# A change to a kernel

A Trainium2 kernel in raw Bass. Each change is traced through the code before it is run; then its result is given, and at the end why.

## The inputs

From the reference program:

~~~python
D_MODEL = 1024
BATCH = 1
SEQ = 512
DEPTH = 2
CHUNK = 64
Q_BLOCK = 128
N_A_LAYERS = DEPTH // 2
N_B_LAYERS = DEPTH - N_A_LAYERS
SSM_GROUP = 16
N_GROUPS = D_MODEL // SSM_GROUP
SSM_STATE = 64
HEAD_DIM = 64
N_HEADS = D_MODEL // HEAD_DIM
D_FF = 2816
CONV_W = 3
EPS = 1e-6
DT_MIN = 1e-3
DT_MAX = 1e-1
N_B_LAYERS_2 = DEPTH // 2
N_A_LAYERS_2 = DEPTH - N_B_LAYERS_2
SSM_EXPAND = 2
SSM_D_INNER = SSM_EXPAND * D_MODEL
SSM_HEAD_DIM = 64
SSM_HEADS = SSM_D_INNER // SSM_HEAD_DIM
SSM_GROUPS = 8
SSM_HEADS_PER_GROUP = SSM_HEADS // SSM_GROUPS
SSM_STATE_2 = 128
SSM_CONV = 4
SSM_CONV_DIM = SSM_D_INNER + 2 * SSM_GROUPS * SSM_STATE_2
SSM_IN_DIM = 2 * SSM_D_INNER + 2 * SSM_GROUPS * SSM_STATE_2 + SSM_HEADS
SSD_CHUNK = CHUNK
DIFF_HEAD_DIM = 64
DIFF_V_DIM = 2 * DIFF_HEAD_DIM
DIFF_HEADS = D_MODEL // DIFF_V_DIM
DIFF_WIDTH = DIFF_HEADS * DIFF_V_DIM
KV_DIM = DIFF_HEADS * 2 * DIFF_HEAD_DIM + DIFF_WIDTH
ALIBI_MAX_EXP = 8.0
EPS_2 = 1e-5
def setup_inputs(seed=0):
    out = dict(first_inputs(seed))
    for name, value in second_inputs(seed + 1).items():
        if name != "x":
            out[name + "_2"] = value
    return out
def setup_inputs(seed=0):
    import zlib
    import numpy as np
    out = dict(_drawn_inputs(seed))
    spreads = {}
    factors = {'a_norm': 4.833,
     'a_lam_re': 8.0,
     'kv_norm': 4.156,
     'k_norm': 8.0,
     'b_norm': 8.0,
     'b_q_norm': 8.0,
     'ffn_conv_b': 3.42,
     'a_conv_b_2': 6.801,
     'a_d_skip_2': 3.691,
     'kv_norm_g_2': 4.271,
     'b_norm_g_2': 4.195,
     'b_lambda_2': 8.0,
     'b_sub_g_2': 7.287}
    for name, (base, spread) in spreads.items():
        noise = np.random.default_rng([zlib.crc32(name.encode()), seed]).standard_normal(out[name].shape)
        drawn = base * np.exp(spread * noise) if base else spread * noise
        out[name] = __import__('jax').numpy.asarray(drawn.astype(out[name].dtype))
    for name, factor in factors.items():
        out[name] = (out[name] * factor).astype(out[name].dtype)
    return out
~~~

## The kernel

This version passes the check below. Parts that the changes do not touch are left out, as marked.

~~~python
import math
from contextlib import ExitStack
import numpy as np
import concourse.bass as bass
from concourse import mybir
P = 128
T = 512
D = 1024
F_FF = 2816
NF = F_FF // P
HALF = NF // 2
G5 = 64
NQ = 8
F32 = mybir.dt.float32
R32 = mybir.dt.float32r
BF16 = mybir.dt.bfloat16
ALU = mybir.AluOpType
ACT = mybir.ActivationFunctionType
AX = mybir.AxisListType
LAMBDA_INIT = 0.8 - 0.6 * math.exp(-0.3)
STAGES = ("s5", "ffn0", "att1", "ffn1", "mamba", "att2")
PARAMS = [
    ("a_norm", 8), ("kv_norm", 8), ("b_norm", 8), ("ffn_norm0", 8), ("ffn_norm1", 8), ("a_d", 8),
    ("k_norm", 1), ("q_norm", 1), ("fcw0", 3 * NF), ("fcw1", 3 * NF), ("fcb0", NF), ("fcb1", NF),
    ("m_norm", 8), ("m_cw", 4 * 32), ("m_cb", 32), ("m_d", 16), ("m_gn", 16), ("m_dtb", 32), ("m_al", 32),
    ("kv2_norm", 8), ("b2_norm", 8), ("sub_g", 1), ("fin", 8), ("lam", 256),
    ("lre", G5), ("lim", G5), ("ldt", G5),
]
PCOL = {}
# ... lines 30 to 33 left out
NPAR = _n
CONSTS = [("ones", 128), ("bd64", 128), ("ident", 128), ("ntri", 128), ("nones", 128), ("upper", 128),
          ("slower", 128), ("nupper", 128), ("low", 128), ("turn", 128), ("mturn", 128), ("count", 64), ("alibi", 512)]
CCOL = {}
# ... lines 38 to 41 left out
NCON = _n
def constants():
# ... lines 44 to 53 left out
    out["turn"], out["mturn"] = turn, -turn
    out["count"] = np.broadcast_to(np.arange(64.0)[None, :], (P, 64))
    k = np.arange(512)[None, :] - 384
    dist = -np.abs(p - k).astype(np.float64)
# ... lines 58 to 61 left out
    def __init__(self, sem):
        self.sem = sem
        self.val = None
class Queues:
    ENG = ("pe", "act", "dve", "pool", "sp")
    def __init__(self, nc, ctx):
        self.nc = nc
        self.q = {e: [] for e in self.ENG}
        self.sem = {e: ctx.enter_context(nc.semaphore(f"done_{e}")) for e in self.ENG if e != "sp"}
        self.ctx = ctx
        self.last = {}
        self.names = 0
        self.dma = {}
    def put(self, eng, fn, waits, inc=True, where=None, table=None):
        tok = Tok(eng) if inc else None
        (self.q[eng] if where is None else where).append((fn, [w for w in waits if w is not None], tok, table))
        if inc:
            self.last[eng] = tok
        return tok
    def dma_sem(self, name):
        self.dma[name] = [self.ctx.enter_context(self.nc.semaphore(name)), 0]
        return name
    def put_dma(self, eng, fn, name, waits, where=None):
        self.dma[name][1] += 16
        tok = Tok(name)
        tok.val = self.dma[name][1]
        (self.q[eng] if where is None else where).append((fn, [w for w in waits if w is not None], name, None))
        return tok
    def marker(self, eng):
        m = []
        self.q[eng].append(m)
        return m
    def flat(self, eng):
        for item in self.q[eng]:
            if isinstance(item, list):
                yield from item
            else:
                yield item
    def number(self):
        for eng in self.ENG:
            n = 0
            for _, _, tok, _ in self.flat(eng):
                if isinstance(tok, Tok):
                    n += 1
                    tok.val = n
    def play(self, eng, e):
        seen = {}
        loaded = None
        for fn, waits, tok, table in self.flat(eng):
            if table == "exp":
                table = "log_exp" if loaded == "log_exp" else "tanh"
            if table is not None and table != loaded:
# ... lines 114 to 129 left out
    def __init__(self, bufs):
        self.bufs = bufs
        self.free = [[] for _ in bufs]
        self.n = 0
    def take(self):
        i = self.n % len(self.bufs)
        assert self.n < len(self.bufs) or self.free[i], "taken again before its release was queued"
        self.n += 1
        waits = self.free[i]
        self.free[i] = []
        return self.bufs[i], waits, self.free[i]
def parted(slots, *sizes):
    out, a = [], 0
    for n in sizes:
        r = Slots(slots.bufs[a:a + n])
        r.free = slots.free[a:a + n]
        out.append(r)
        a += n
    return out
def rejoin(slots, *parts):
    slots.free = [f for r in parts for f in r.free]
    slots.n = len(slots.bufs) if all(slots.free) else 0
def interleave(*gens):
    gens = list(gens)
    while gens:
        for g in list(gens):
            if next(g, "end") == "end":
                gens.remove(g)
def blend(*pairs):
    rest = [[g, 0, n] for g, n in pairs]
    while rest:
        p = min(rest, key=lambda x: (x[1] + 0.5) / x[2])
        p[1] += 1
        if next(p[0], "end") == "end":
            rest.remove(p)
def build_program(nc, d, stages=STAGES):
    ctx = ExitStack()
    units = []
    with ctx:
        Q = Queues(nc, ctx)
        def V(fn, *w):
            return Q.put("dve", fn, w)
        def A(fn, *w, table=None):
            return Q.put("act", fn, w, table=table)
        def G(fn, *w):
            return Q.put("pool", fn, w)
        def PE(fn, *w, inc=False):
            return Q.put("pe", fn, w, inc=inc)
        def sb(c, name, shape, dt=F32):
            return c.enter_context(nc.sbuf_tensor(name, shape, dt))
# ... lines 180 to 184 left out
        RAW, NH, LA = 5, 3, 2
# ... lines 186 to 189 left out
        bank = Slots([ctx.enter_context(nc.psum_tensor(f"bank{i}", [P, T], F32)) for i in range(8)])
        def pc(name, i=0, n=1, rows=P):
            o = PCOL[name][0]
            return par[0:rows, o + i:o + i + n]
        def cc(name):
            o, n = CCOL[name]
            return con[:, o:o + n]
# ... lines 197 to 228 left out
        def pieces(kts):
            return [(0, kts)] if kts <= 8 else [(0, (kts + 1) // 2), ((kts + 1) // 2, kts)]
# ... lines 231 to 247 left out
        def xin(tx):
            return lambda k: (xh[:, k, :], xl[:, k, :], tx[k])
        def split(k, src, waits, xw, hi=None, lo=None):
            H = xh[:, k, :] if hi is None else hi
            L = xl[:, k, :] if lo is None else lo
            a = A(lambda e: e.activation(H, src, ACT.Copy), *waits, *xw)
            v = V(lambda e: e.tensor_tensor(L, src, H.bitcast(F32), ALU.subtract), a, *xw)
            return [a, v]
        xrel = [[] for _ in range(8)]
        def xuse(t):
            for k in range(8):
                xrel[k][:] = [t]
        def rsqrt_start(b, tb, bf, n, eps):
# ... lines 261 to 264 left out
            t2 = A(lambda e: e.activation(y[:, :], v[:, :], ACT.Ln), t1, *w2, table="log_exp")
            t3 = A(lambda e: e.activation(y[:, :], y[:, :], ACT.Exp, scale=-0.5), t2, table="log_exp")
            def finish():
                s, w3, f3 = tmp.take()
                t4 = V(lambda e: e.scalar_tensor_tensor(out=s[:, :], in0=y[:, :], scalar=-0.5, in1=y[:, :],
                                                        op0=ALU.mult, op1=ALU.mult), t3, *w3)
                t5 = V(lambda e: e.tensor_tensor(s[:, :], s[:, :], v[:, :], ALU.mult), t4)
                f1.append(t5)
                t6 = V(lambda e: e.scalar_tensor_tensor(out=y[:, :], in0=s[:, :], scalar=1.5, in1=y[:, :],
                                                        op0=ALU.add, op1=ALU.mult), t5)
                f3.append(t6)
                return y, t6, f2
            return finish
        def rsqrt(b, tb, bf, n, eps):
            return rsqrt_start(b, tb, bf, n, eps)()
        def square_sum(srcs, lhs, ring=None):
            b, bw, bf = (ring or bank).take()
            for i, (src, ts) in enumerate(srcs):
                q, w, f = tmp.take()
                ta = A(lambda e, q=q, src=src: e.activation(q[:, :], src, ACT.Square), *ts, *w)
                t = PE(lambda e, q=q, i=i: e.matmul(b[:, :], lhs, q[:, :], start=(i == 0),
                                                    stop=(i == len(srcs) - 1)),
                       ta, ld, *(bw if i == 0 else []), inc=True)
                f.append(t)
            return b, t, bf
        rs_keep = sb(ctx, "rs_keep", [P, T])
        rs_free = []
        def rms(eps, th, src=None):
            src = h if src is None else src
            b, t, bf = square_sum([(src[:, k, :], th[k]) for k in range(8)], cc("ones"))
            y, ty, yf = rsqrt(b, t, bf, D, eps)
            t = V(lambda e: e.tensor_copy(rs_keep[:, :], y[:, :]), ty, *rs_free)
            rs_free.clear()
            yf.append(t)
            return t
        def normed(trs, gname, src=None, out=None):
            src = h if src is None else src
            tx = []
            for k in range(8):
                s, w, f = tmp.take()
                t = V(lambda e, k=k, s=s: e.scalar_tensor_tensor(
                    out=s[:, :], in0=src[:, k, :], scalar=pc(gname, k), in1=rs_keep[:, :],
                    op0=ALU.mult, op1=ALU.mult), trs, *w)
                rs_free.append(t)
                if out is None:
                    ts = split(k, s[:, :], [t], xrel[k])
                    f.extend(ts)
                    tx.append(ts)
                else:
                    out(k, s, t, f)
            return tx
        def add_h(m, b, t, bf, th):
            t2 = V(lambda e: e.tensor_tensor(h[:, m, :], h[:, m, :], b[:, :], ALU.add), t, *th[m])
            bf.append(t2)
            return [t2]
        def barrier():
            return [Q.last[e] for e in ("pe", "act", "dve", "pool") if e in Q.last]
        def s5(th_in):
            c5 = ExitStack()
            with c5:
                NC, W = 64, NQ
# ... lines 326 to 337 left out
                def ring(name, shape, n):
                    r = Slots([sb(c5, f"{name}{i}", shape) for i in range(n)])
                    for f in r.free:
                        f.extend(t0)
                    return r
                BTs = ring("BT", [P, W, P], 2)
# ... lines 344 to 356 left out
                S = lambda i: sm[:, i, :]
                st = {}
                last = [ld]
                def v(fn, *ws):
                    last[0] = V(fn, last[0], *ws)
                    return last[0]
                def a(fn, *ws, table=None):
                    last[0] = A(fn, last[0], *ws, table=table)
                    return last[0]
                def tt(o, x, y, op):
                    return v(lambda e: e.tensor_tensor(o, x, y, op))
                def cmul(o, x, y, t1, t2):
                    tt(o[0], x[0], y[0], ALU.mult)
                    tt(t1, x[1], y[1], ALU.mult)
                    tt(o[1], x[0], y[1], ALU.mult)
                    tt(t2, x[1], y[0], ALU.mult)
                    tt(o[0], o[0], t1, ALU.subtract)
                    tt(o[1], o[1], t2, ALU.add)
# ... lines 375 to 378 left out
                MAGIC = 12582912.0
                TP = 2.0 * math.pi
# ... lines 381 to 383 left out
                def prep():
                    lre, lim, ldt = pc("lre", 0, w), pc("lim", 0, w), pc("ldt", 0, w)
                    last[0] = A(lambda e: e.activation(S(0), ldt, ACT.Exp), ld, *t0, table="log_exp")
                    tt(S(1), lre, S(0), ALU.mult)
                    tt(S(2), lim, S(0), ALU.mult)
                    a(lambda e: e.activation(S(3), S(1), ACT.Exp), table="log_exp")
                    a(lambda e: e.activation(S(6), S(1), ACT.Exp, scale=8.0), table="log_exp")
                    v(lambda e: e.tensor_scalar(S(10), S(2), 1.0 / TP, None, ALU.mult))
                    v(lambda e: e.tensor_scalar(S(10), S(10), MAGIC, -MAGIC, ALU.add, ALU.add))
# ... lines 393 to 408 left out
                    for k in (1, 2, 4):
                        def view(z, i, n):
                            return pw[:, z, :, i:i + n]
                        def bc(z, i, n):
                            return pw[:, z, :, i:i + 1].broadcast_to([P, w, n])
                        cmul((view(0, k + 1, k), view(1, k + 1, k)), (view(0, 1, k), view(1, 1, k)),
                             (bc(0, k, k), bc(1, k, k)), cb_[:, 0, :, 0:k], cb_[:, 1, :, 0:k])
# ... lines 416 to 430 left out
                    t1, t2 = (Bp[:, 4 * i:4 * i + 4, :].rearrange("p a b -> p (a b)")
                              .rearrange("p (g k) -> p g k", k=8) for i in range(2))
                    b8 = lambda i: S(i).unsqueeze(2).broadcast_to([P, w, 8])
                    cmul((cb_[:, 0], cb_[:, 1]), (pw[:, 0, :, 0:8], pw[:, 1, :, 0:8]), (b8(11), b8(12)), t1, t2)
                    st["prep"] = last[0]
# ... lines 436 to 450 left out
                def mats(q):
# ... lines 452 to 455 left out
                    K = kk[:, q % 2]
                    l = [st["prep"]]
                    def vv(fn, *ws):
                        l[0] = V(fn, l[0], *ws)
                        return l[0]
                    def stack(dst, top, bot):
                        vv(lambda e: e.tensor_scalar(dst[0:64], top[0][0:64], top[1], None, ALU.mult))
                        vv(lambda e: e.tensor_scalar(dst[64:128], bot[0][64:128], bot[1], None, ALU.mult))
                    def combine(out, n, i1, i2, *ws):
                        sh = [P, W, n, 16]
                        scr = hv(Bs, n)
                        vv(lambda e: e.tensor_tensor(out, K[:, 0, :, 0:n].unsqueeze(3).broadcast_to(sh),
                                                     bcin[:, i1].unsqueeze(2).broadcast_to(sh), ALU.mult), tb, *ws)
                        vv(lambda e: e.tensor_tensor(scr, K[:, 1, :, 0:n].unsqueeze(3).broadcast_to(sh),
                                                     bcin[:, i2].unsqueeze(2).broadcast_to(sh), ALU.mult),
                           tz)
                        vv(lambda e: e.tensor_tensor(out, out, scr, ALU.add))
                    def hv(t, n):
                        return t[:, :, 0:n * 16].rearrange("p g (k h) -> p g k h", h=16)
# ... lines 475 to 526 left out
                def load_u(q):
                    U, w1, fU = Us.take()
                    src = d["ud"][q * P:(q + 1) * P, :].rearrange("(g h) (s c) -> s h g c", h=16, s=8)
                    for s in range(8):
                        tu = Q.put_dma("sp", lambda e, s=s: e.dma_start(
                            U[s * 16:(s + 1) * 16, :, :], src[7 - s]), f"ul{q % 3}", [st[("ud", q)], *w1])
                    st[("U", q)] = U, tu, fU
                def scan(q):
# ... lines 535 to 540 left out
                    def vv(fn, *ws):
                        l[0] = V(fn, l[0], *ws)
                        return l[0]
                    rsc, w9, f9 = wk.take()
                    vv(lambda e: e.tensor_tensor(rsc[:, :, :], tau[:, gs].unsqueeze(2).broadcast_to([P, W, NC]),
                                                 cc("count")[:, 0:NC].unsqueeze(1).broadcast_to([P, W, NC]),
                                                 ALU.mult), *w9)
                    vv(lambda e: e.tensor_scalar(rc_, rsc[:, :, :], MAGIC, -MAGIC, ALU.add, ALU.add), *w2)
                    vv(lambda e: e.tensor_tensor(rsc[:, :, :], rsc[:, :, :], rc_, ALU.subtract))
                    t1 = A(lambda e: e.activation(rs_, rsc[:, :, :], ACT.Sin, scale=6.283185), l[0], table="sin")
                    t2 = A(lambda e: e.activation(rc_, rsc[:, :, :], ACT.Abs, scale=6.283185), l[0])
                    vv(lambda e: e.tensor_scalar(rc_, rc_, -1.0, math.pi / 2, ALU.mult, ALU.add), t2)
                    t3 = A(lambda e: e.activation(rc_, rc_, ACT.Sin), l[0], table="sin")
# ... lines 554 to 575 left out
                    Ss, w5, f5 = wk.take()
                    vv(lambda e: e.tensor_copy(rho[:, :, :], S(6)[:, gs].unsqueeze(2).broadcast_to([P, W, NC])),
                       *st.get("rho", []))
                    vv(lambda e: e.memset(rho[:, :, 0:1], 0.0))
# ... lines 580 to 619 left out
                def post(m):
# ... lines 621 to 626 left out
                    yield
                    t = V(lambda e: e.scalar_tensor_tensor(out=y[:, :], in0=u[:, :], scalar=pc("a_d", m),
                                                           in1=y[:, :], op0=ALU.mult, op1=ALU.add), ty, tu)
                    f2.append(t)
                    t = A(lambda e: e.activation(y[:, :], y[:, :], ACT.Gelu_apprx_tanh), t, table="gelu")
                    ts = split(m, y[:, :], [t], xrel[m])
                    f1.extend(ts)
                    txy.append(ts)
                    yield
                def ahead():
                    yield from prep()
                    yield from mats(0)
                    yield from mats(1)
# ... lines 640 to 662 left out
                for m in range(8):
                    bv_, tv, fv = group("a_w_glu", m, 8, xin(txy))
                    bg, tg, fg = group("a_w_glu", 8 + m, 8, xin(txy))
                    s, sw, sf = tmp.take()
                    ta = A(lambda e, s=s, bg=bg: e.activation(s[:, :], bg[:, :], ACT.Sigmoid), tg, *sw,
                           table="sigmoid")
                    fg.append(ta)
                    t1 = V(lambda e, s=s, bv_=bv_: e.tensor_tensor(s[:, :], s[:, :], bv_[:, :], ALU.mult), ta, tv)
                    fv.append(t1)
                    t1 = V(lambda e, s=s, m=m: e.tensor_tensor(s[:, :], s[:, :], xp[:, m, :], ALU.add), t1)
# ... lines 673 to 679 left out
        def ffn(layer, th):
            cf = ExitStack()
            with cf:
# ... lines 683 to 688 left out
                for f in act.free:
                    f.extend(t0)
                for f in gt.free:
                    f.extend(t0)
                tx = normed(rms(1e-6, th), f"ffn_norm{layer}")
                cw, cbn = f"fcw{layer}", f"fcb{layer}"
                for half in range(2):
                    xa = []
                    for f in range(half * HALF, (half + 1) * HALF):
# ... lines 698 to 703 left out
                        t2 = V(lambda e, g=g, r=raw_, f=f: e.tensor_scalar(
                            g[:, :], r[:, :], pc(cw, 2 * NF + f), pc(cbn, f), ALU.mult, ALU.add), t1, ld, *w2)
                        t3 = V(lambda e, g=g, r=raw_, f=f: e.scalar_tensor_tensor(
                            out=g[:, 1:T], in0=r[:, 0:T - 1], scalar=pc(cw, NF + f), in1=g[:, 1:T],
                            op0=ALU.mult, op1=ALU.add), t2)
                        t4 = V(lambda e, g=g, r=raw_, f=f: e.scalar_tensor_tensor(
                            out=g[:, 2:T], in0=r[:, 0:T - 2], scalar=pc(cw, f), in1=g[:, 2:T],
                            op0=ALU.mult, op1=ALU.add), t3)
                        f1.append(t4)
# ... lines 713 to 716 left out
                        ts = split(0, g[:, :], [t6], w3, H, L)
                        f2.extend(ts)
                        xa.append((H, L, ts, f3))
                    for m in range(8):
# ... lines 721 to 753 left out
        def att1(th):
            ca = ExitStack()
            with ca:
# ... lines 757 to 765 left out
                tmk = V(lambda e: e.tensor_scalar(mkb[:, :], cc("ntri"), 1e30, None, ALU.mult), ld)
                def head_norm(dst, m, b, t, bf, gname, scale):
                    t1 = A(lambda e: e.activation(dst[:, m, :], b[:, :], ACT.Copy), t, *t0)
                    bf.append(t1)
                    b2, t2, f2 = square_sum([(dst[:, m, :], [t1])], cc("bd64"))
                    y, t3, yf = rsqrt(b2, t2, f2, 64, 1e-6)
                    t4 = V(lambda e: e.scalar_tensor_tensor(out=dst[:, m, :], in0=dst[:, m, :],
                                                            scalar=pc(gname), in1=y[:, :],
                                                            op0=ALU.mult, op1=ALU.mult), t3)
                    yf.append(t4)
                    if scale:
                        t4 = V(lambda e: e.tensor_scalar(dst[:, m, :], dst[:, m, :], scale, None, ALU.mult), t4)
                    return t4
                trs = rms(1e-6, th)
# ... lines 780 to 792 left out
                PL = {0: (0, 0), 1: (1, 0), 3: (1, 384), 2: (2, 0)}
                OF = {0: 0, 1: 512, 3: 896, 2: 1024}
                N = {j: T - P * j for j in range(4)}
                sps, wws = Slots(spb), Slots(wwb)
                for s_ in (sps, wws):
                    for f in s_.free:
                        f.extend(t0)
                txo = []
                st = {}
                def scores(hd):
# ... lines 803 to 817 left out
                    for bi, (o, n) in enumerate(((0, 512), (512, 512), (1024, 256))):
# ... lines 819 to 821 left out
                        t1 = A(lambda e, s=s, b=b, n=n: e.activation(s[:, 0:n], b[:, 0:n], ACT.Abs), t, *sw)
                        t2 = A(lambda e, s=s, n=n: e.activation(s[:, 0:n], s[:, 0:n], ACT.Exp, scale=-1.0), t1, table="log_exp")
                        t3 = A(lambda e, s=s, n=n: e.activation(s[:, 0:n], s[:, 0:n], ACT.Ln, bias=1.0), t2, table="log_exp")
                        t4 = V(lambda e, s=s, n=n, b=b, sv=sv: e.scalar_tensor_tensor(
                            out=sv, in0=b[:, 0:n], scalar=0.0, in1=s[:, 0:n], op0=ALU.max, op1=ALU.add),
# ... lines 827 to 829 left out
                def sums(hd):
                    bs, sp, f, tg = st[hd]
                    for i in range(4):
                        bi, o = PL[i]
                        b = bs[bi][0]
                        for j in range(i, 4):
                            L = cc("ntri") if j == i else cc("nones")
# ... lines 837 to 843 left out
                    for bi, (o, n) in enumerate(((0, 512), (512, 512), (1024, 256))):
                        b, _, bf = bs[bi]
                        t1 = A(lambda e, b=b, n=n, o=o: e.activation(ww[:, o:o + n], b[:, 0:n], ACT.Exp), t, *w, table="log_exp")
                        bf.append(t1)
                    st[hd] = (ww, f2, [t1])
# ... lines 849 to 879 left out
        def mamba(th):
            cm = ExitStack()
            with cm:
# ... lines 883 to 892 left out
                aneg = sb(cm, "aneg", [P, 32])
                bias = sb(cm, "mbias", [P, 10, 32])
                acsT = sb(cm, "acsT", [32, T])
                t0 = barrier()
                E_, cbS, bcS, uS = Slots(Eb), Slots(cbs), Slots(bcT), Slots(list(range(8)))
                for s_ in (E_, cbS, bcS, uS):
                    for f in s_.free:
                        f.extend(t0)
                gS = Slots([0, 1])
                for f in gS.free:
                    f.extend(t0)
                half = par[:, PCOL["m_cw"][0]:PCOL["m_cb"][0] + 32]
                tcw = V(lambda e: e.tensor_scalar(half, half, 0.5, None, ALU.mult), ld)
                tx = normed(rms(1e-5, th), "m_norm")
                bk, bm, br, by = parted(bank, 3, 2, 1, 2)
                WH, WL, w1, w2, wf = weights(("a_w_in_2", "N32", 6144, 0, 8), 256)
                b, bw, bf = bk.take()
                for tb in range(4):
                    for k in range(8):
                        for n, (X, W) in enumerate(((xh, WH), (xl, WH), (xh, WL))):
                            t = PE(lambda e, tb=tb, k=k, n=n, X=X, W=W, b=b: e.matmul(
                                b[:, tb * 32:(tb + 1) * 32], X[:, k, tb * P:(tb + 1) * P],
                                W[:, k * 32:(k + 1) * 32], start=(tb == 0 and k == 0 and n == 0),
                                stop=(k == 7 and n == 2), skip_group_check=True),
                                w1, w2, *tx[k], *(bw if tb == 0 and k == 0 and n == 0 else []),
                                inc=(k == 7 and n == 2))
                wf.append(t)
                s, sw, sf = tmp.take()
                xb = s[:, 0:128].rearrange("p (t h) -> p t h", t=4)
                xe = s[:, 128:256].rearrange("p (t h) -> p t h", t=4)
                t = V(lambda e, b=b: e.tensor_tensor(xb, b[:, 0:128].rearrange("p (t h) -> p t h", t=4),
                                                pc("m_dtb", 0, 32).unsqueeze(1).broadcast_to([P, 4, 32]),
                                                ALU.add), t, ld, *sw)
                bf.append(t)
                t = A(lambda e: e.activation(xe, xb, ACT.Abs), t)
                t = A(lambda e: e.activation(xe, xe, ACT.Exp, scale=-1.0), t, table="log_exp")
                t = A(lambda e: e.activation(xe, xe, ACT.Ln, bias=1.0), t, table="log_exp")
                t = V(lambda e: e.scalar_tensor_tensor(out=dtk[:, :, :], in0=xb, scalar=0.0, in1=xe,
                                                       op0=ALU.max, op1=ALU.add), t, *t0)
                sf.append(t)
                tdt = t
                t = A(lambda e: e.activation(aneg[:, :], pc("m_al", 0, 32), ACT.Exp), ld, *t0, table="log_exp")
                t = V(lambda e: e.scalar_tensor_tensor(
                    out=adt[:, :, :], in0=dtk[:, :, :], scalar=-1.0,
                    in1=aneg[:, :].unsqueeze(1).broadcast_to([P, 4, 32]), op0=ALU.mult, op1=ALU.mult), t, tdt)
                tadt = t
                OFF = {}
                n = 4
                for j in range(4):
                    for i in range(j + 1, 4):
                        OFF[(j, i)] = n
                        n += 1
                b, bw, bf = bk.take()
                first = True
                for j in range(4):
                    t = PE(lambda e, j=j, b=b, first=first: e.matmul(
                        b[:, j * 32:(j + 1) * 32], cc("nupper"), adt[:, j, :], start=first, stop=True,
                        skip_group_check=True), tadt, *(bw if first else []), inc=True)
                    first = False
                for (j, i), n in OFF.items():
                    mids = list(range(j + 1, i))
                    t = PE(lambda e, j=j, n=n, mids=mids, b=b: e.matmul(
                        b[:, n * 32:(n + 1) * 32], cc("slower"), adt[:, j, :], start=False, stop=not mids,
                        skip_group_check=True), inc=True)
                    for m_ in mids:
                        t = PE(lambda e, n=n, m_=m_, mids=mids, b=b: e.matmul(
                            b[:, n * 32:(n + 1) * 32], cc("ones"), adt[:, m_, :], start=False,
                            stop=(m_ == mids[-1]), skip_group_check=True), inc=True)
                tbias = A(lambda e, b=b: e.activation(bias[:, :, :], b[:, 0:320].rearrange("p (n h) -> p n h", h=32),
                                                 ACT.Copy), t, *t0)
                bf.append(tbias)
                b, bw, bf = bk.take()
                for j in range(4):
                    t = PE(lambda e, j=j, b=b: e.matmul(
                        b[0:32, j * P:(j + 1) * P], adt[:, j, :], cc("upper"), start=(j == 0), stop=True,
                        skip_group_check=True), tadt, *(bw if j == 0 else []), inc=(j == 3))
                tacs = A(lambda e, b=b: e.activation(acsT[:, :], b[0:32, :], ACT.Copy), t, *t0)
                bf.append(tacs)
                def conv(ch, b, t, bf, dst, wdst):
                    t2 = V(lambda e: e.tensor_scalar(dst, b[:, :], pc("m_cw", 3 * 32 + ch), pc("m_cb", ch),
                                                     ALU.mult, ALU.add), t, tcw, *wdst)
                    for j in range(1, 4):
                        t2 = V(lambda e, j=j: e.scalar_tensor_tensor(
                            out=dst[:, j:T], in0=b[:, 0:T - j], scalar=pc("m_cw", (3 - j) * 32 + ch),
                            in1=dst[:, j:T], op0=ALU.mult, op1=ALU.add), t2)
                    bf.append(t2)
                    def finish():
                        r, w1, f1 = tmp.take()
                        ta = A(lambda e: e.activation(r[:, :], dst, ACT.Tanh), t2, *w1, table="tanh")
                        tb = V(lambda e: e.scalar_tensor_tensor(out=dst, in0=r[:, :], scalar=1.0, in1=dst,
                                                                op0=ALU.add, op1=ALU.mult), ta)
                        f1.append(tb)
                        return tb
                    return finish
                gst = {}
                def dense_g(g):
                    def conv_later(tile, ch, dst, wdst):
                        b, t, bf = group("a_w_in_2", tile, 8, xin(tx), ring=bk)
                        return lambda: conv(ch, b, t, bf, dst, wdst)
                    Bt, w1, fB = bcS.take()
                    cB = conv_later(32 + g, 16 + g, Bt[:, :], w1)
                    yield
                    Ct, w2, fC = bcS.take()
                    fin_b = cB()
                    cC = conv_later(40 + g, 24 + g, Ct[:, :], w2)
                    yield
                    gi, gw, gf = gS.take()
                    X, XT, Z = xs[gi], xt[gi], zs[gi]
                    tX = []
                    tB = fin_b()
                    fin_c = cC()
                    c0 = conv_later(16 + 2 * g, 2 * g, X[:, 0, :], gw)
                    yield
                    tC = fin_c()
                    fin_0 = c0()
                    c1 = conv_later(17 + 2 * g, 2 * g + 1, X[:, 1, :], gw)
                    yield
                    tX.append(fin_0())
                    fin_1 = c1()
                    zb = [group("a_w_in_2", 2 * g, 8, xin(tx), ring=bk)]
                    cb, w3, fcb = cbS.take()
                    tcb = []
                    pieces_ = [[(j, j, j * P) for j in range(4)],
                               [(0, 1, 0), (0, 2, P), (0, 3, 2 * P)],
                               [(1, 2, 0), (1, 3, P), (2, 3, 2 * P)]]
                    for pi, pcs in enumerate(pieces_):
                        bb, bw, bbf = bm.take()
                        runs = []
                        for j, i_, o in pcs:
                            if pi and runs and runs[-1][0] == j:
                                runs[-1][2] += 1
                            else:
                                runs.append([j, i_, 1, o])
                        for n, (j, i_, cnt, o) in enumerate(runs):
                            t = PE(lambda e, j=j, i_=i_, cnt=cnt, o=o, n=n, bb=bb: e.matmul(
                                bb[:, o:o + cnt * P], Bt[:, j * P:(j + 1) * P],
                                Ct[:, i_ * P:(i_ + cnt) * P], start=(n == 0), stop=True,
                                skip_group_check=True), tB, tC, *(bw if n == 0 else []),
                                inc=(n == len(runs) - 1))
                        n0 = (0, 4, 7)[pi]
                        n1 = (4, 7, 10)[pi]
                        tc = A(lambda e, bb=bb, n0=n0, n1=n1: e.activation(
                            cb[:, n0:n1, :], bb[:, 0:(n1 - n0) * P].rearrange("p (n c) -> p n c", c=P),
                            ACT.Copy), t, *w3)
                        bbf.append(tc)
                        tcb.append(tc)
                    fB.append(t)
                    fC.append(t)
                    yield
                    tXT = []
                    tZ = []
                    def token_major(i):
                        bb, bw, bbf = bm.take()
                        for tb in range(4):
                            tp = PE(lambda e, tb=tb: e.transpose(
                                bb[:, tb * P:(tb + 1) * P], X[:, i, tb * P:(tb + 1) * P], cc("ident")),
                                tX[i], *(bw if tb == 0 else []), inc=(tb == 3))
                        def scaled():
                            for hh in range(2):
                                hd = 4 * g + 2 * i + hh
                                t2 = V(lambda e, hh=hh, hd=hd: e.tensor_tensor(
                                    XT[:, :, (2 * i + hh) * 64:(2 * i + hh + 1) * 64],
                                    bb[:, :].rearrange("p (t c) -> p t c", t=4)[:, :, hh * 64:(hh + 1) * 64],
                                    dtk[:, :, hd:hd + 1].broadcast_to([P, 4, 64]), ALU.mult), tp, tdt, *gw)
                            bbf.append(t2)
                            tXT.append(t2)
                        return scaled
                    def gate(i):
                        b, t, bf = zb[i]
                        r, w1, f1 = tmp.take()
                        t1 = A(lambda e: e.activation(r[:, :], b[:, :], ACT.Tanh, scale=0.5), t, *w1,
                               table="tanh")
                        t2 = V(lambda e: e.scalar_tensor_tensor(
                            out=Z[:, i, :], in0=r[:, :], scalar=1.0, in1=b[:, :], op0=ALU.add, op1=ALU.mult),
                            t1, *gw)
                        bf.append(t2)
                        f1.append(t2)
                        tZ.append(t2)
                    gate(0)
                    tX.append(fin_1())
                    zb.append(group("a_w_in_2", 2 * g + 1, 8, xin(tx), ring=bk))
                    if g == 7:
                        xuse(zb[1][1])
                    sc0 = token_major(0)
                    yield
                    sc0()
                    token_major(1)()
                    gate(1)
                    gst[g] = (X, XT, Z, cb, tX, tXT, tZ, tcb, fcb, gf)
                    yield
                txu = {}
                est = {}
                def spread(hd):
                    rb, rw, rf = br.take()
                    t = PE(lambda e: e.matmul(
                        rb[:, :], con[0:32, CCOL["ident"][0] + hd:CCOL["ident"][0] + hd + 1]
                        .broadcast_to([32, P]), acsT[:, :], start=True, stop=True),
                        ld, tacs, *rw, inc=True)
                    est[hd] = rb, t, rf
                def decay(hd):
                    rb, t, rf = est[hd]
                    E, ew, ef = E_.take()
                    R = rb[:, :].rearrange("p (i c) -> p i c", i=4)
                    for j in range(4):
                        V(lambda e, j=j: e.scalar_tensor_tensor(
                            out=E[:, j, :], in0=R[:, j, :], scalar=bias[:, j, hd:hd + 1], in1=cc("low"),
                            op0=ALU.add, op1=ALU.add), t, tbias, *ew)
                    for n0, cnt, i0 in ((4, 3, 1), (7, 2, 2), (9, 1, 3)):
                        t1 = V(lambda e, n0=n0, cnt=cnt, i0=i0: e.tensor_tensor(
                            E[:, n0:n0 + cnt, :], R[:, i0:i0 + cnt, :],
                            bias[:, n0:n0 + cnt, hd:hd + 1].broadcast_to([P, cnt, P]), ALU.add),
                            t, tbias, *ew)
                    rf.append(t1)
                    t2 = A(lambda e: e.activation(E[:, :, :], E[:, :, :], ACT.Exp), t1, table="exp")
                    est[hd] = (E, t2, ef)
                def ssd(g):
                    X, XT, Z, cb, tX, tXT, tZ, tcb, fcb, gf = gst[g]
                    us, ybs, ty = [], {}, {}
                    def update(i):
                        yb, yf = ybs[i]
                        t6 = V(lambda e: e.scalar_tensor_tensor(
                            out=X[:, i, :], in0=X[:, i, :], scalar=pc("m_d", 2 * g + i), in1=yb[:, :],
                            op0=ALU.mult, op1=ALU.add), ty[i], tX[i])
                        yf.append(t6)
                        us.append(V(lambda e: e.scalar_tensor_tensor(
                            out=X[:, i, :], in0=X[:, i, :], scalar=0.5, in1=Z[:, i, :], op0=ALU.mult,
                            op1=ALU.mult), t6, tZ[i]))
                    for r in range(4):
                        hd = 4 * g + r
                        if hd < 31:
                            decay(hd + 1)
                        if r == 2:
                            update(0)
                        yield
                        E, t2, ef = est[hd]
                        t4 = V(lambda e, E=E: e.tensor_tensor(E[:, :, :], E[:, :, :], cb[:, :, :], ALU.mult),
                               t2, *tcb)
                        if r % 2 == 0:
                            yb, yw, yf = by.take()
                        ybs[r // 2] = yb, yf
                        ro_ = slice(64 * (r % 2), 64 * (r % 2) + 64)
                        for j in range(4):
                            for (o, cnt, n0) in ((j, 1, j), (j + 1, 3 - j, OFF.get((j, j + 1)))):
                                if cnt == 0:
                                    continue
                                t5 = PE(lambda e, j=j, o=o, cnt=cnt, n0=n0, yb=yb, E=E, r=r, ro_=ro_: e.matmul(
                                    yb[ro_, o * P:(o + cnt) * P], XT[:, j, r * 64:(r + 1) * 64],
                                    E[:, n0:n0 + cnt, :].rearrange("p n c -> p (n c)"),
                                    start=(j == 0 and o == 0), stop=(j == min(o + cnt - 1, 3)),
                                    skip_group_check=True), t4, tXT[r // 2],
                                    *(yw if j == 0 and o == 0 and r % 2 == 0 else []), inc=(j == 3))
                        ef.append(t5)
                        ty[r // 2] = t5
                        if hd < 30:
                            spread(hd + 2)
                        yield
                    update(1)
                    fcb.append(t4)
                    sq, w1, f1 = tmp.take()
                    sq2, w2, f2 = tmp.take()
                    t = V(lambda e: e.tensor_tensor(sq[:, :], X[:, 0, :], X[:, 0, :], ALU.mult), us[0], *w1)
                    ta = A(lambda e: e.activation(sq2[:, :], X[:, 1, :], ACT.Square), us[1], *w2)
                    t = V(lambda e: e.tensor_tensor(sq[:, :], sq[:, :], sq2[:, :], ALU.add), t, ta)
                    f2.append(t)
                    yield
                    b, bw, bf = by.take()
                    t = PE(lambda e: e.matmul(b[:, :], cc("ones"), sq[:, :], start=True, stop=True), t, ld, *bw,
                           inc=True)
                    f1.append(t)
                    yield
                    newton = rsqrt_start(b, t, bf, 256, 1e-5)
                    yield
                    y, ty, yf = newton()
                    for i in range(2):
                        t8 = V(lambda e, i=i, y=y, g=g: e.scalar_tensor_tensor(
                            out=X[:, i, :], in0=X[:, i, :], scalar=pc("m_gn", 2 * g + i), in1=y[:, :],
                            op0=ALU.mult, op1=ALU.mult), ty)
                        kslot, uw, uf = uS.take()
                        ts = split(0, X[:, i, :], [t8], uw, uh[:, kslot, :], ul[:, kslot, :])
                        gf.extend(ts)
                        txu[2 * g + i] = (uh[:, kslot, :], ul[:, kslot, :], ts, uf)
                    yf.append(t8)
                    gf.append(t5)
                    yield
                def out_part(q, ms):
                    late = None
                    for m in ms:
                        if late:
                            th[late[0]] = add_h(*late, th)
                        b, t, bf = group("a_w_out_2", m, 4, lambda k: txu[4 * q + k][:3], k0=4 * q, ring=bk)
                        if m == 7:
                            for k in range(4):
                                txu[4 * q + k][3].append(t)
                        late = m, b, t, bf
                        yield
                    th[late[0]] = add_h(*late, th)
                    yield
                interleave(dense_g(0))
                spread(0)
                decay(0)
                spread(1)
                for g in range(8):
                    q = g // 2 - 1
                    blend((ssd(g), 13), *([(dense_g(g + 1), 7)] if g < 7 else []),
                          *([(out_part(q, range(4 * (g % 2), 4 * (g % 2) + 4)), 5)] if q >= 0 else []))
                interleave(out_part(3, range(8)))
                rejoin(bank, bk, bm, br, by)
                return th
        def att2(th):
            ca = ExitStack()
            with ca:
                kT = sb(ca, "k2T", [P, 8, T])
                qT = sb(ca, "q2T", [P, 8, T])
                Vt = sb(ca, "V2t", [P, 4, D])
                oB = qT
                Sb = Slots([sb(ca, f"S{i}", [P, 2, T]) for i in range(2)])
                wb = Slots([sb(ca, f"w2_{i}", [P, T]) for i in range(2)])
                wT = Slots([sb(ca, f"wT{i}", [P, 10, P]) for i in range(1)])
                gS2 = Slots([sb(ca, f"gate2_{i}", [P, T]) for i in range(2)])
                small = sb(ca, "small2", [P, 16, 8])
# ... lines 1213 to 1215 left out
                for s_ in (Sb, wb, wT, sml, gS2):
                    for f in s_.free:
                        f.extend(t0)
                s, sw, sf = tmp.take()
                ll = pc("lam", 0, 256).rearrange("p (a b c) -> p a b c", a=2, b=2)
                pr = s[:, 0:128].rearrange("p (a c) -> p a c", a=2)
                t = V(lambda e: e.tensor_tensor(pr, ll[:, :, 0, :], ll[:, :, 1, :], ALU.mult), ld, *sw)
                t = V(lambda e: e.tensor_reduce(lam[:, 0:2], pr, AX.X, ALU.add), t, *t0)
                sf.append(t)
                t = A(lambda e: e.activation(lam[:, 2:4], lam[:, 0:2], ACT.Exp), t, table="log_exp")
                t = V(lambda e: e.tensor_tensor(lam[:, 4:5], lam[:, 3:4], lam[:, 2:3], ALU.subtract), t)
                tlam = V(lambda e: e.tensor_scalar(lam[:, 5:6], lam[:, 4:5], -LAMBDA_INIT, None, ALU.add), t)
                tsub = V(lambda e: e.tensor_scalar(lam[:, 6:7], pc("sub_g"), 1.0 - LAMBDA_INIT, None, ALU.mult),
                         *t0, ld)
                trs = rms(1e-5, th)
# ... lines 1231 to 1240 left out
                for m in range(8):
                    b, t, bf = group("b_w_in_2", m, 8, xin(tx))
                    t1 = A(lambda e, b=b, m=m: e.activation(qT[:, m, :], b[:, :], ACT.Copy, scale=0.125), t, *t0)
                    bf.append(t1)
                    tq.append(t1)
                og = {}
                gates = {}
                def gate(hd):
                    b, t, bf = group("b_w_in_2", 8 + hd, 8, xin(tx))
                    s, sw, sf = gS2.take()
                    t4 = A(lambda e, s=s, b=b: e.activation(s[:, :], b[:, :], ACT.Silu), t, *sw, table="silu")
                    bf.append(t4)
                    gates[hd] = (s, t4, sf)
                    if hd == 7:
                        xuse(t)
                    yield
                BL = {}
# ... lines 1258 to 1262 left out
                def heads(hd):
# ... lines 1264 to 1266 left out
                    for i in range(4):
# ... lines 1268 to 1283 left out
                        for c in range(2):
                            t2 = A(lambda e, sv=sv, S_=S_, nk=nk, c=c: e.activation(
                                S_[:, c, 0:nk], S_[:, c, 0:nk], ACT.Exp, bias=sv[:, c:c + 1],
                                accum_out=sv[:, 2 + c:3 + c]), t1, table="log_exp")
                        t3 = V(lambda e, sv=sv: e.reciprocal(sv[:, 4:6], sv[:, 2:4]), t2)
# ... lines 1289 to 1358 left out
            def store(k, s, t, f):
                f.append(Q.put_dma("sp", lambda e: e.dma_start(ov[:, k, :], s[:, :]), f"out{k}", [t]))
# ... lines 1361 to 1367 left out
        def _(e):
            Q.play("pe", e)
        @block.scalar
        def _(e):
            Q.play("act", e)
        @block.vector
        def _(e):
            Q.play("dve", e)
        @block.gpsimd
        def _(e):
            Q.play("pool", e)
        @block.sync
        def _(e):
            Q.play("sp", e)
            for name in (*(f"out{k}" for k in range(8)), "ud0", "ud1", "kd0", "kd1", "kdz", "yd0", "yd1"):
                if name in Q.dma:
                    e.wait_ge(Q.dma[name][0], Q.dma[name][1])
    return units
def _pack(inputs):
    f = {n: np.asarray(a) for n, a in inputs.items()}
    def cols(v):
        return np.ascontiguousarray(np.reshape(v, (-1, P)).T)
    def rep(v):
        return np.broadcast_to(np.reshape(v, (1, -1)), (P, np.size(v)))
    pp = {
        "a_norm": cols(f["a_norm"]), "kv_norm": cols(f["kv_norm"]), "b_norm": cols(f["b_norm"]),
        "ffn_norm0": cols(f["ffn_norm"][0]), "ffn_norm1": cols(f["ffn_norm"][1]), "a_d": cols(f["a_d"]),
        "k_norm": np.tile(f["k_norm"].reshape(64, 1), (2, 1)), "q_norm": np.tile(f["b_q_norm"].reshape(64, 1), (2, 1)),
        "fcw0": cols(f["ffn_conv_w"][0]), "fcw1": cols(f["ffn_conv_w"][1]),
        "fcb0": cols(f["ffn_conv_b"][0]), "fcb1": cols(f["ffn_conv_b"][1]),
        "m_norm": cols(f["a_norm_g_2"]), "m_cw": cols(f["a_conv_w_2"]), "m_cb": cols(f["a_conv_b_2"]),
        "m_d": cols(np.repeat(f["a_d_skip_2"].reshape(-1), 64)), "m_gn": cols(f["a_gate_norm_g_2"]),
        "m_dtb": rep(f["a_dt_bias_2"]), "m_al": rep(f["a_a_log_2"]),
        "kv2_norm": cols(f["kv_norm_g_2"]), "b2_norm": cols(f["b_norm_g_2"]), "sub_g": cols(f["b_sub_g_2"]),
        "fin": cols(f["final_norm_g_2"]), "lam": rep(f["b_lambda_2"]),
        "lre": np.tile(f["a_lam_re"][0].T, (2, 1)), "lim": np.tile(f["a_lam_im"][0].T, (2, 1)),
# ... lines 1404 to 1406 left out
    b = [np.tile(np.transpose(f[n][0], (1, 0, 2)), (2, 1, 1)) for n in ("a_b_re", "a_b_im")]
    c = [np.tile(np.transpose(f[n][0], (2, 0, 1)), (2, 1, 1)) for n in ("a_c_re", "a_c_im")]
# ... lines 1409 to 1431 left out
def total_weights(stages):
    n = {"s5": 3 * D * D, "ffn0": 3 * D * F_FF, "ffn1": 3 * D * F_FF, "att1": 4 * D * D,
         "mamba": D * 6176 + 2 * D * D, "att2": 5 * D * D}
    return sum(n[s] for s in stages)
def make(nc, stages=STAGES):
    d = {}
    for name, shape in (("w", [total_weights(stages)]), ("par", [P, NPAR]), ("con", [P, NCON]),
# ... lines 1439 to 1444 left out
        d[name] = nc.dram_tensor("d_" + name, shape, F32, kind="ExternalInput").ap()
    if stages[0] == "s5":
        for name, shape in (("ud", [D, T]), ("yd", [D, T]), ("kd", [16, G5, 240])):
            d[name] = nc.dram_tensor("d_" + name, shape, F32, kind="Internal").ap()
    d["out"] = nc.dram_tensor("d_out", [D, T], F32, kind="ExternalOutput").ap()
    return build_program(nc, d, stages)
def arrays_for(inputs, units, stages=STAGES):
    par, bc5, xn, xp = _pack(inputs)
    a = {"w": _weights(inputs, units), "par": par, "con": constants()}
    if stages[0] == "s5":
        a.update(bc5=bc5, xp=xp)
    else:
        a.update(xn=xn)
    return {"d_" + n: v for n, v in a.items()}
def kernel(**inputs):
    import concourse.bacc as _bacc
    from concourse.bass_utils import run_bass_kernel_spmd as _run
    nc = _bacc.Bacc("TRN2", target_bir_lowering=False, num_devices=1)
    units = make(nc)
    r = _run(nc, [arrays_for(inputs, units)], core_ids=[0])
    return np.ascontiguousarray(np.asarray(r.results[0]["d_out"]).T)[None]
~~~

## The check

Each version is built for the chip and then run in the instruction-level simulator with its race detector on. The run must end, and the outputs must be finite and agree with the reference within bounds. A version can fail by a data race, a semaphore race, a deadlock, NaN or inf, wrong values, a read of memory that it has not written, or a refusal by the build. The simulator fills memory that was never written with NaN and refuses most reads of bytes that still belong to an earlier tile.

## Change 1, to the kernel above

~~~diff
--- before.py
+++ after.py
@@ -969,8 +969,8 @@
                 tacs = A(lambda e, b=b: e.activation(acsT[:, :], b[0:32, :], ACT.Copy), t, *t0)
                 bf.append(tacs)
                 def conv(ch, b, t, bf, dst, wdst):
-                    t2 = V(lambda e: e.tensor_scalar(dst, b[:, :], pc("m_cw", 3 * 32 + ch), pc("m_cb", ch),
-                                                     ALU.mult, ALU.add), t, tcw, *wdst)
+                    t2 = A(lambda e: e.activation(dst, b[:, :], ACT.Identity, scale=pc("m_cw", 3 * 32 + ch),
+                                                  bias=pc("m_cb", ch)), t, tcw, *wdst)
                     for j in range(1, 4):
                         t2 = V(lambda e, j=j: e.scalar_tensor_tensor(
                             out=dst[:, j:T], in0=b[:, 0:T - j], scalar=pc("m_cw", (3 - j) * 32 + ch),
@@ -1094,17 +1094,17 @@
                     E, ew, ef = E_.take()
                     R = rb[:, :].rearrange("p (i c) -> p i c", i=4)
                     for j in range(4):
-                        V(lambda e, j=j: e.scalar_tensor_tensor(
+                        t1 = V(lambda e, j=j: e.scalar_tensor_tensor(
                             out=E[:, j, :], in0=R[:, j, :], scalar=bias[:, j, hd:hd + 1], in1=cc("low"),
                             op0=ALU.add, op1=ALU.add), t, tbias, *ew)
                     for n0, cnt, i0 in ((4, 3, 1), (7, 2, 2), (9, 1, 3)):
-                        t1 = V(lambda e, n0=n0, cnt=cnt, i0=i0: e.tensor_tensor(
-                            E[:, n0:n0 + cnt, :], R[:, i0:i0 + cnt, :],
-                            bias[:, n0:n0 + cnt, hd:hd + 1].broadcast_to([P, cnt, P]), ALU.add),
-                            t, tbias, *ew)
-                    rf.append(t1)
-                    t2 = A(lambda e: e.activation(E[:, :, :], E[:, :, :], ACT.Exp), t1, table="exp")
-                    est[hd] = (E, t2, ef)
+                        for i in range(cnt):
+                            ta = A(lambda e, n=n0 + i, i=i0 + i: e.activation(
+                                E[:, n, :], R[:, i, :], ACT.Exp, bias=bias[:, n, hd:hd + 1]),
+                                t, tbias, *ew, table="exp")
+                    rf.extend([t1, ta])
+                    ta = A(lambda e: e.activation(E[:, 0:4, :], E[:, 0:4, :], ACT.Exp), t1, table="exp")
+                    est[hd] = (E, [ta], ef)
                 def ssd(g):
                     X, XT, Z, cb, tX, tXT, tZ, tcb, fcb, gf = gst[g]
                     us, ybs, ty = [], {}, {}
@@ -1126,7 +1126,9 @@
                         yield
                         E, t2, ef = est[hd]
                         t4 = V(lambda e, E=E: e.tensor_tensor(E[:, :, :], E[:, :, :], cb[:, :, :], ALU.mult),
-                               t2, *tcb)
+                               *t2, *tcb)
+                        if hd < 30:
+                            spread(hd + 2)
                         if r % 2 == 0:
                             yb, yw, yf = by.take()
                         ybs[r // 2] = yb, yf
@@ -1143,8 +1145,6 @@
                                     *(yw if j == 0 and o == 0 and r % 2 == 0 else []), inc=(j == 3))
                         ef.append(t5)
                         ty[r // 2] = t5
-                        if hd < 30:
-                            spread(hd + 2)
                         yield
                     update(1)
                     fcb.append(t4)
~~~

### Trace

1. The hunks, in order.
- `conv`: the first tap moves from `V(... tensor_scalar ...)` to `A(... activation(dst, b[:, :], ACT.Identity, scale=..., bias=...))`. It touches the `bk` PSUM bank, `dst` (a `bcT` or `xs` slot) and `par` columns `m_cw` and `m_cb`.
- `decay`, diagonal: the four DVE writes of `E[:, j, :]` now bind `t1`.
- `decay`, off-diagonal: three DVE adds become six ACT `Exp` calls with a per-partition bias, reading the `br` bank and writing `E[:, 4..9, :]`.
- `decay`, end: `rf.extend([t1, ta])`. The in-place `Exp` covers only `E[:, 0:4, :]`. `est[hd]` now holds a list.
- `ssd`: `*t2` replaces `t2`, and `spread(hd + 2)` moves from after the y matmuls to before `by.take()`.

2. `conv` values. The old form was `b*w + c`. ScalarE computes `func(scale * in + bias)`, so Identity gives the same value. Both operands are `[P, 1]` F32 columns of `par`, and `dst` is F32 in SBUF. By the Trainium skill's ScalarE page, scale and bias may be per-partition pointers and PSUM may be the source, so the operands are legal. The call names no table. That page lists identity among the filler functions present in every set, so whichever set `play` has loaded serves it. The load lines of `play` are left out.

3. `conv` ordering. Is `par` halved before ACT reads it? `half` covers `m_cw` through 32 columns of `m_cb` and is written by `tcw`, a DVE token; the ACT call waits on `t, tcw, *wdst`. The DVE taps j=1..3 then wait on `t2`. The j=1 tap waits on ACT, which follows `t` and `tcw`, so its reads of `b` and `m_cw` are ordered transitively. ACT and DVE never read this bank together, because j=1 needs the first result. `bf.append(t2)` records the j=3 DVE token, which is after the ACT read.

4. Is the old content of `dst` released for a write from a new engine? For X slots `wdst` is `gw`, fed by `gf.extend(ts)` (the ACT and DVE reads of X in `split`) and `gf.append(t5)` (a PE token later than the transposes of X). The DVE updates of X come before `t8`, which `ts` waits on. For Bt and Ct the release is `fB.append(t)` and `fC.append(t)`, the last score matmul. First trips carry `t0 = barrier()`. The write is ordered.

5. Off-diagonal indices. `(4,3,1)`: n=4,5,6 with R blocks 1,2,3. `(7,2,2)`: n=7,8 with blocks 2,3. `(9,1,3)`: n=9 with block 3. These equal the old slices, and `OFF` assigns (0,1..3)=4..6, (1,2..3)=7,8, (2,3)=9. The value was exp(R + bias) and stays exp(R + bias). The diagonals keep `low` and get their own Exp. All ten blocks are exponentiated exactly once. The lambda defaults bind `n` and `i`, while `E`, `R` and `hd` are local to the call.

6. Are the new ACT writes ordered against the earlier use of the E slot? Each waits on `t, tbias, *ew`. `ew` holds `t5`, the last y matmul of the slot's former head, which itself waited on `t4`. First use has `t0`. `bias` was written by `tbias`, which is in the waits. The diagonal Exp waits on `t1`, the j=3 DVE op; DVE runs its instructions in FIFO order and the count covers j=0..2.

7. Does `t4` see all of E? It waits on `*t2` = the final `ta`. The six off-diagonal Exps precede it on ACT, a strict FIFO by the skill, and each increments `done_act` because `A` has `inc` true. A wait for the last count includes them. The list is unpacked, and no other printed line reads it as a single token.

8. `br` bank release. At `rf.extend([t1, ta])`, `ta` is the last off-diagonal Exp, the last ACT read of R, since the diagonal Exp is bound later and reads only E. `t1` is the last DVE read of R. The next `spread` therefore waits for both readers.

9. The moved `spread`. `br` has one bank. Head 0, r=0: before the loop `spread(0)`, `decay(0)`, `spread(1)`; then `decay(1)` fills `rf`, then `spread(2)` takes it, so the `take` assertion holds. Middle hd=15: `decay(16)`, then `spread(17)`. hd=29: `decay(30)`, `spread(31)`. hd=30: `decay(31)`, no spread. hd=31: neither.
Can PE block itself? `spread(hd+2)` now stands ahead of the y matmuls of hd and waits on `decay(hd+1)`. That needs `spread(hd+1)` and the E slot's release. With a single E slot the assertion in `take` would already fire at `decay(1)`, and otherwise any release waited for has been queued earlier. Every token waited on is queued before its waiter, so no cycle forms. `spread` uses a `br` bank, never the `by` bank of the y group, so the accumulation flags of `yb` are untouched.

10. New concurrency on the R bank. The DVE diagonals and ACT off-diagonals both wait only on `t`, `tbias` and `*ew`, and read the same bank and all four quadrants. Nothing orders these two streams. Is that a failure? Both are reads, so no byte can change between them, and a data race needs a write. The PSUM page does warn that ScalarE-read with VectorE-read on one bank × quadrant raises `PSUM_COLLISION` on silicon. Whether the simulator flags read against read is not shown by any printed line. This stays open as the one real risk and would be outcome B.

11. SBUF neighbours of that overlap: ACT writes `E[:, 4:10]` while DVE writes `E[:, 0:4]`, which are disjoint bytes. No new buffer is allocated, so space does not change. The Exps carry `table="exp"`, which `play` maps to `log_exp` or `tanh`, and the skill places tanh in `exp_and_others`.

12. Weighing. Values, indices, slot releases and queue order all close. The riskiest new access is the ACT read of `R[:, i, :]` beside the DVE read. Against the next PE write it is closed by `rf.extend([t1, ta])`; against the DVE read it is read beside read, harmless to data but a bank collision on hardware. The forecast is a pass, with a bank conflict as the alternative.

Verdict before the run: it passes the check (chance of passing: 66 in 100).

### Result

The version failed with a data race.

~~~text
PsumBankConflict: PSUM bank conflict (core 0): Activation READ(bank5) and the earlier DVE READ(bank5) both use PSUM bank 5, partitions 0-31, and nothing orders them: the earlier instruction is DVE instruction #1092 and engine Activation is only synchronized with DVE instructions through #1082.
Prior Instruction I-14972 : DVE TensorScalarPtr out=[dt.float32@mE0_set+384:[[1280, 128], [1, 128]]] in=[dt.float32@bank5_set+384:[[512, 128], [1, 128]], dt.float32@mbias_set+96:[[320, 128], [1, 1]], dt.float32@con_set+1024:[[1984, 128], [1, 128]]] op0=AluOpType.add reverse0=False op1=AluOpType.add reverse1=False apply_transpose=False is_tensor_scalar_addr=False is_scalar_tensor_tensor=True is_tensor_tensor_scan=False negate_second_output=False  update:S[done_dve]++1
Current Instruction I-11448 : ACT Activation wait:S[done_act]>=828 out=[dt.float32@mE0_set+512:[[1280, 128], [1, 128]]] in=[dt.float32@bank5_set+128:[[512, 128], [1, 128]], dt.float32@mbias_set+128:[[320, 128], [1, 1]], 1, 0] func=ActivationFunctionType.Exp  update:S[done_act]++1
~~~

## Trying a fix

Step 10 found this fault. On bank5, ACT I-11448, the first off-diagonal Exp (n=4), can meet DVE #1092 (I-14972), the j=3 diagonal; ACT knows DVE only through #1082. The Exps need a wait on `t1`.

~~~diff
--- before.py
+++ after.py
@@ -1102,5 +1102,5 @@
                             ta = A(lambda e, n=n0 + i, i=i0 + i: e.activation(
                                 E[:, n, :], R[:, i, :], ACT.Exp, bias=bias[:, n, hd:hd + 1]),
-                                t, tbias, *ew, table="exp")
+                                t1, t, tbias, *ew, table="exp")
                     rf.extend([t1, ta])
                     ta = A(lambda e: e.activation(E[:, 0:4, :], E[:, 0:4, :], ACT.Exp), t1, table="exp")
~~~

`t1` is the last DVE read of R, so waiting for its count puts all four diagonal reads before every off-diagonal Exp; the next `spread` still waits for both readers. `t1` is queued before these Exps and depends only on earlier work, so no cycle arises, and no buffer is added. The remaining risk is a second fault hidden behind this conflict, such as in `conv` or the moved `spread`; their printed waits close, so a pass is likely. Chance of passing: 90 in 100.

The patched version passed the check.

The pass confirms that the six off-diagonal `Exp` calls, once they wait on `t1`, clear the bank conflict, and that no second fault stood behind it in this check; the patched version was not run on a chip. The patch cures the fault. It gives up the overlap of the ScalarE `Exp` calls with the VectorE diagonal adds of the same head. The `t` beside `t1` is redundant but harmless.

## Why change 1 failed

The Trainium skill's PSUM page gives the deciding rule: two different engines that access one bank and quadrant must be ordered, read against read and disjoint columns included. Before the change all seven reads of R stood on VectorE, in one queue, and ScalarE's `Exp` touched only E in SBUF and waited on the last of them.

A run on a chip would go wrong where the streams overlap: the page reports `PSUM_COLLISION` on 20 of 20 executes for this pairing, with mostly wrong data in the colliding reads.

The trace in hindsight. Step 10 found the exact pair, wrote "Nothing orders these two streams" and cited the read-read collision. It then argued that "a data race needs a write" and left open whether the simulator flags two reads. The PSUM page includes reads against reads in the collision rule, so the finding should have decided the forecast.

Step 12 is false where it calls the overlap "harmless to data": the page states that colliding readers mostly get wrong data. Step 10's "no byte can change between them" misses the same point, since the fault lies in the simultaneous access and not in changed bytes.

The printed waits showed it before the run: `t, tbias, *ew` on both engines, with `t1` first waited for by the diagonal `Exp`. Step 8 is right about the release of the bank to PE, but that release orders nothing between the ACT and DVE reads of the same head.

To carry over. When an access to PSUM moves from one engine to another, check that a wait orders it against every access of another engine to the same bank and quadrant, even if both only read or their columns are disjoint.
